# A change to a kernel

A Trainium2 kernel in Tile. Each change is traced through the code before it is run; then its result is given, and at the end why.

## The inputs

From the reference program:

~~~python
D_MODEL = 2048
BATCH = 1
SEQ = 256
DEPTH = 1
LRU_WIDTH = D_MODEL
LRU_HEADS = 16
LRU_HEAD_DIM = LRU_WIDTH // LRU_HEADS
CONV_W = 4
LRU_C = 8.0
HEAD_DIM = 128
N_Q_HEADS = 16
N_KV_HEADS = 4
GQA_GROUP = N_Q_HEADS // N_KV_HEADS
WINDOW = 128
ATTN_WIDTH = N_Q_HEADS * HEAD_DIM
KV_WIDTH = N_KV_HEADS * HEAD_DIM
N_BRANCHES = 2
C_IN = 2 * LRU_WIDTH + ATTN_WIDTH + 2 * KV_WIDTH + N_BRANCHES * D_MODEL
SPLITS = tuple(np.cumsum([LRU_WIDTH, LRU_WIDTH, ATTN_WIDTH, KV_WIDTH, KV_WIDTH]).tolist())
FFN_HIDDEN = int(math.ceil(8 * D_MODEL / 3 / 256) * 256)
N_MOD = 6
EPS = 1e-6
N_MIXERS = 3
GLA_HEADS = 4
GLA_DK = D_MODEL // 2
GLA_DV = D_MODEL
GLA_HK = GLA_DK // GLA_HEADS
GLA_HV = GLA_DV // GLA_HEADS
GLA_RANK = 16
GLA_TAU = 16.0
GLA_CHUNK = 64
GLA_IN = 2 * GLA_DK + 2 * GLA_DV + GLA_RANK
POOL_WINDOWS = (2, 4, 8, 16)
POOL_GROUPS = 4
POOL_GW = D_MODEL // POOL_GROUPS
DIFF_HEADS = 8
DIFF_HD = D_MODEL // DIFF_HEADS // 2
DIFF_VD = 2 * DIFF_HD
Q_BLOCK = 128
def setup_inputs(seed=0):
    out = dict(first_inputs(seed))
    for name, value in second_inputs(seed + 1).items():
        if name != "x":
            out[name + "_2"] = value
    return out
def setup_inputs(seed=0):
    import zlib
    import numpy as np
    out = dict(_drawn_inputs(seed))
    spreads = {}
    factors = {'norm1_g': 3.294,
     'b_in': 3.503,
     'conv_b': 4.308,
     'lru_ba': 8.0,
     'lru_bx': 8.0,
     'sinks': 5.418,
     'norm2_g': 3.482,
     'gla_g_norm_2': 6.731}
    for name, (base, spread) in spreads.items():
        noise = np.random.default_rng([zlib.crc32(name.encode()), seed]).standard_normal(out[name].shape)
        drawn = base * np.exp(spread * noise) if base else spread * noise
        out[name] = __import__('jax').numpy.asarray(drawn.astype(out[name].dtype))
    for name, factor in factors.items():
        out[name] = (out[name] * factor).astype(out[name].dtype)
    return out
~~~

## The kernel

This version passes the check below.

~~~python
from contextlib import ExitStack
import numpy as np
import concourse.bacc as bacc
import concourse.bass as bass
import concourse.tile as tile
from concourse import mybir
from concourse._compat import with_exitstack
from concourse.bass_utils import run_bass_kernel_spmd
F32 = mybir.dt.float32
F32R = mybir.dt.float32r
U8 = mybir.dt.uint8
AF = mybir.ActivationFunctionType
ALU = mybir.AluOpType
AX = mybir.AxisListType
P = 128
D = 2048
T = 256
NK = D // P
NG = NK // 4
EPS = 1e-6
PREP = 2000
SLOTS, MVS, RAWS, HIS, LOS = 24, 6, 3, 3, 3
NEG = -3.0e38
HEADS = 16
KVH = 4
FFN = 5632
FG = FFN // 512
GH = 4
LEVELS = (128, 64, 32, 16, 8, 4, 2, 1)
CONTIGUOUS = (slice(0, P), slice(P, 2 * P))
EVERY_SECOND = (slice(0, 256, 2), slice(1, 256, 2))
ORDERS = {"w_attn_out": EVERY_SECOND, "w_o": EVERY_SECOND, "w_ffn_out": EVERY_SECOND}
VEC = (
    ("c", 16), ("norm1_g", 16), ("b_in", 88), ("conv_w", 64), ("conv_b", 16),
    ("lru_ba", 16), ("lru_bx", 16), ("lru_lambda", 16), ("norm2_g", 16),
    ("final_g", 16), ("ng0", 16), ("ng1", 16), ("gla_b_a", 8),
    ("gla_g_norm", 4), ("ada_b", 96), ("sinks", 16),
)
VOFF = {}
_o = 0
for _n, _w in VEC:
    VOFF[_n] = _o
    _o += _w
NVEC = _o
@with_exitstack
def block_pair_kernel(ctx: ExitStack, tc: tile.TileContext, a: dict):
    nc = tc.nc
    const = ctx.enter_context(tc.tile_pool(name="const", bufs=1))
    xpool = ctx.enter_context(tc.tile_pool(name="xpool", bufs=1))
    act = ctx.enter_context(tc.tile_pool(name="act", bufs=SLOTS))
    small = ctx.enter_context(tc.tile_pool(name="small", bufs=2))
    mvw = ctx.enter_context(tc.tile_pool(name="mvw", bufs=MVS))
    rawp = ctx.enter_context(tc.tile_pool(name="rawp", bufs=RAWS))
    hip = ctx.enter_context(tc.tile_pool(name="hip", bufs=HIS))
    lop = ctx.enter_context(tc.tile_pool(name="lop", bufs=LOS))
    psum = ctx.enter_context(tc.tile_pool(name="psum", bufs=8, space=bass.MemoryType.PSUM))
    def slot(name, dtype=F32, shape=None):
        return act.tile(shape or [P, 4, T], dtype, tag="a", name=name)
    def bank(name, shape=None):
        return psum.tile(shape or [P, 512], F32, tag="m", name=name)
    def f32(ap):
        return ap.bitcast(F32)
    class Pair:
        def __init__(self, name):
            self.t = [slot(name, F32R, [P, 2, 2, T]) for _ in range(2)]
        def both(self, kk):
            return self.t[kk // 2][:, kk % 2, :, :]
        def hi(self, kk):
            return self.t[kk // 2][:, kk % 2, 0, :]
        def lo(self, kk):
            return self.t[kk // 2][:, kk % 2, 1, :]
        def his(self, b):
            return self.t[b][:, :, 0, :]
        def los(self, b):
            return self.t[b][:, :, 1, :]
    def halves(t):
        return [t[:, 0:2, :], t[:, 2:4, :]]
    vec = const.tile([P, NVEC], F32, name="vec")
    nc.sync.dma_start(vec, a["vec"])
    x = [xpool.tile([P, 4, T], F32, name=f"x{g}") for g in range(NG)]
    ident = const.tile([P, P], F32, name="ident")
    amask = const.tile([P, 384], F32, name="amask")
    lmask = const.tile([P, 8, P], U8, name="lmask")
    ones = const.tile([P, P], F32, name="ones")
    nc.vector.memset(ones, 1.0)
    onesd = const.tile([P, P], F32, name="onesd")
    nc.vector.memset(onesd, 1.0 / D)
    onesv = const.tile([P, P], F32, name="onesv")
    nc.vector.memset(onesv, 1.0 / 512)
    eps = const.tile([P, 1], F32, name="eps")
    nc.vector.memset(eps, EPS)
    def v(name, j=0, n=1):
        return vec[:, VOFF[name] + j:VOFF[name] + j + n]
    tasks = []
    clock = [0]
    steps = []
    credit = [0.0, 0.0]
    def advance(task):
        try:
            task[0] = clock[0] + next(task[1])
        except StopIteration:
            task[0] = None
            tasks.remove(task)
    def spawn(gen, delay=0):
        task = [clock[0] + delay, gen]
        tasks.append(task)
        return task
    def finish(*those):
        for task in those:
            while task[0] is not None:
                advance(task)
    def pump():
        clock[0] += 1
        for task in list(tasks):
            if task[0] is not None and task[0] <= clock[0]:
                advance(task)
        credit[0] += credit[1]
        while credit[0] >= 1.0 and steps:
            credit[0] -= 1.0
            steps.pop(0)()
    def load(ap):
        raw = rawp.tile([P, 4, 512], F32, tag="raw", name="raw")
        nc.sync.dma_start(raw, ap)
        return raw
    lead = [0]
    def split(ap):
        parts = []
        with tc.high_priority(offset=lead[0]):
            raw = load(ap)
            for b in range(2):
                rb = raw[:, 2 * b:2 * b + 2, :]
                hi = hip.tile([P, 2, 512], F32R, tag="hi", name="hi")
                nc.scalar.activation(hi, rb, AF.Copy)
                lo = lop.tile([P, 2, 512], F32R, tag="lo", name="lo")
                nc.vector.tensor_tensor(lo, rb, f32(hi), ALU.subtract)
                parts.append((hi, lo))
        return parts
    def accumulate(ps, ap, src, first, last, tokens=False):
        parts = split(ap)
        for kk in range(4):
            hi, lo = parts[kk // 2]
            wk = kk % 2
            fst, lst = first and kk == 0, last and kk == 3
            if tokens:
                for t in range(2):
                    tsl = slice(t * P, (t + 1) * P)
                    xh, xl = src.hi(kk)[:, tsl], src.lo(kk)[:, tsl]
                    nc.tensor.matmul(ps[t], xh, hi[:, wk, :], start=fst, stop=False)
                    nc.tensor.matmul(ps[t], xh, lo[:, wk, :], start=False, stop=False)
                    nc.tensor.matmul(ps[t], xl, hi[:, wk, :], start=False, stop=lst)
                continue
            for f in range(4):
                wsl = slice(f * P, (f + 1) * P)
                o = ps[f // 2][:, f % 2, :]
                nc.tensor.matmul(o, hi[:, wk, wsl], src.hi(kk), start=fst and f % 2 == 0,
                                 stop=False, skip_group_check=True)
                nc.tensor.matmul(o, hi[:, wk, wsl], src.lo(kk), start=False, stop=False,
                                 skip_group_check=True)
                nc.tensor.matmul(o, lo[:, wk, wsl], src.hi(kk), start=False, stop=lst,
                                 skip_group_check=True)
    def banks(name, tokens=False):
        return [bank(name, [P, 512] if tokens else [P, 2, T]) for _ in range(2)]
    def project(chunks, src, name, tokens=False):
        ps = banks(name, tokens)
        n = len(chunks)
        for c in range(n):
            accumulate(ps, chunks[c], src[c], c == 0, c == n - 1, tokens)
            if c < n - 1:
                pump()
        return ps
    def chunks_of(wname, g, ks=None):
        w = a[wname]
        return [w[g, k] for k in (range(w.shape[1]) if ks is None else ks)]
    def pairs_of(ps, ap, srcs, first, last, order=CONTIGUOUS):
        with tc.high_priority(offset=lead[0]):
            n = len(srcs)
            raw = rawp.tile([P, n, 4, 256], F32, tag="raw", name="raw")
            nc.sync.dma_start(raw, ap.rearrange("n p k f -> p n k f"))
            parts = []
            for b in range(n):
                hi = hip.tile([P, 4, 256], F32R, tag="hi", name="hi")
                nc.scalar.activation(hi, raw[:, b], AF.Copy)
                lo = lop.tile([P, 4, 256], F32R, tag="lo", name="lo")
                nc.vector.tensor_tensor(lo, raw[:, b], f32(hi), ALU.subtract)
                parts.append((hi, lo))
        for b in range(n):
            hi, lo = parts[b]
            for kk in range(4):
                fst, lst = first and b == 0 and kk == 0, last and b == n - 1 and kk == 3
                for f in range(2):
                    wsl = order[f]
                    nc.tensor.matmul(ps[f], hi[:, kk, wsl], srcs[b].both(kk), start=fst,
                                     stop=False, skip_group_check=True)
                    nc.tensor.matmul(ps[f][:, 1, :], lo[:, kk, wsl], srcs[b].hi(kk), start=False,
                                     stop=lst, skip_group_check=True)
    def features(wname, g, src, name, done, ks=None, before=None):
        w = a[wname]
        ks = list(range(w.shape[1]) if ks is None else ks)
        for s in range(2):
            ps = [bank(name, [P, 2, T]) for _ in range(2)]
            for c in range(0, len(ks), 2):
                part = ks[c:c + 2]
                for i in range(len(part)):
                    if before is not None:
                        before(c + i)
                pairs_of(ps, w[2 * g + s, part[0]:part[-1] + 1], src[c:c + 2], c == 0,
                         c + 2 >= len(ks),
                         ORDERS.get(wname, CONTIGUOUS))
                if c + 2 < len(ks):
                    pump()
            for i in range(2):
                done(2 * s + i, ps[i])
            if s == 0:
                pump()
    def joined(ps, out, bias=0.0):
        tmp = small.tile([P, T], F32, tag="tmp", name="tmp", bufs=3)
        nc.scalar.activation(tmp, ps[:, 1, :], AF.Identity, bias=bias)
        nc.vector.tensor_tensor(out, ps[:, 0, :], tmp, ALU.add)
    def into(o, boff=None):
        def done(f, ps):
            joined(ps, o[:, f, :], 0.0 if boff is None else v("b_in", boff + f))
        return done
    def split_act(src, name):
        p = Pair(name)
        for b, part in enumerate(halves(src)):
            nc.scalar.activation(p.his(b), part, AF.Copy)
            nc.vector.tensor_tensor(p.los(b), part, f32(p.his(b)), ALU.subtract)
        return p
    cact = const.tile([P, 16], F32, name="cact")
    nc.scalar.activation(cact, v("c", 0, 16), AF.Silu)
    mod = const.tile([P, 96], F32, name="mod")
    def matvec(srcs, col, width, done, queue=nc.gpsimd, row=False):
        state = {}
        def step(k):
            def run():
                w = mvw.tile([P, width], F32, tag="mvw", name="mvw")
                queue.dma_start(w, srcs[k])
                if k == 0:
                    state["acc"] = slot("mva", shape=[P, width])
                    nc.vector.tensor_scalar(state["acc"], w, col(0), None, ALU.mult)
                else:
                    nc.vector.scalar_tensor_tensor(state["acc"], w, col(k), state["acc"],
                                                   ALU.mult, ALU.add)
            return run
        def reduce():
            n = width // P
            ps = bank("mvp")
            if row:
                nc.tensor.matmul(ps[:, 0:width], ones, state["acc"], start=True, stop=True)
                done(ps[:, 0:width])
                return
            for f in range(n):
                nc.tensor.matmul(ps[:, f:f + 1], state["acc"][:, f * P:(f + 1) * P],
                                 ones[:, 0:1], start=True, stop=True)
            done(ps[:, 0:n])
        return [step(k) for k in range(NK)] + [reduce]
    def ada_steps(strip, queue=nc.gpsimd):
        def done(ps):
            if strip < 4:
                cols = ((16 + 4 * strip, 0, 4), (4 * strip, 4, 4))
            else:
                cols = ((8 * strip, 0, 8),)
            for j, p, n in cols:
                nc.vector.tensor_tensor(mod[:, j:j + n], ps[:, p:p + n], v("ada_b", j, n), ALU.add)
        return matvec([a["ada_w"][strip, k] for k in range(NK)], lambda k: cact[:, k:k + 1],
                      1024, done, queue)
    class SumSq:
        def __init__(self, name):
            self.acc = None
            self.name = name
        def add(self, xg, scales=None):
            sq = slot("sq")
            if scales is None:
                nc.scalar.activation(sq, xg, AF.Square)
            else:
                for f in range(4):
                    nc.scalar.activation(sq[:, f, :], xg[:, f, :], AF.Square,
                                         scale=scales[:, f:f + 1])
            nc.vector.tensor_tensor(sq[:, 0:2, :], sq[:, 0:2, :], sq[:, 2:4, :], ALU.add)
            if self.acc is None:
                self.acc = small.tile([P, 2, T], F32, tag="ssq", name=self.name)
                nc.vector.tensor_copy(self.acc, sq[:, 0:2, :])
            else:
                nc.vector.tensor_tensor(self.acc, self.acc, sq[:, 0:2, :], ALU.add)
        def mean(self, w):
            ps = bank(self.name + "p", [P, T])
            nc.tensor.matmul(ps, w, self.acc[:, 0, :], start=True, stop=False)
            nc.tensor.matmul(ps, w, self.acc[:, 1, :], start=False, stop=True)
            return ps
    def inv_rms(ms, name):
        std = small.tile([P, T], F32, tag="std", name=name + "s", bufs=1)
        nc.scalar.activation(std, ms, AF.Sqrt, bias=eps)
        inv = small.tile([P, T], F32, tag="inv", name=name)
        nc.vector.reciprocal(inv, std)
        return inv
    def normed(g, gain, inv, shift, name):
        t = slot(name + "t")
        p = Pair(name)
        for f in range(4):
            j = 4 * g + f
            sh = shift[:, j:j + 1]
            nc.vector.scalar_tensor_tensor(t[:, f, :], x[g][:, f, :], gain[:, j:j + 1], inv,
                                           ALU.mult, ALU.mult)
            nc.scalar.activation(p.hi(f), t[:, f, :], AF.Identity, bias=sh)
            nc.vector.scalar_tensor_tensor(p.lo(f), t[:, f, :], sh, f32(p.hi(f)),
                                           ALU.add, ALU.subtract)
        return p
    def gained(g, gain, name):
        p = Pair(name)
        for f in range(4):
            gj = gain[:, 4 * g + f:4 * g + f + 1]
            nc.scalar.activation(p.hi(f), x[g][:, f, :], AF.Copy, scale=gj)
            nc.vector.scalar_tensor_tensor(p.lo(f), x[g][:, f, :], gj, f32(p.hi(f)),
                                           ALU.mult, ALU.subtract)
        return p
    def by_token(inv, name):
        out = small.tile([P, 2], F32, tag="invp", name=name)
        ps = bank("tokps", [P, T])
        for t in range(2):
            nc.tensor.transpose(ps[:, t * P:(t + 1) * P], inv[:, t * P:(t + 1) * P], ident)
            nc.vector.tensor_copy(out[:, t:t + 1], ps[:, t * P:t * P + 1])
        return out
    def pair(ap):
        return ap.unsqueeze(1).to_broadcast([P, 2, T])
    def evac_bias(ps, name, boff, func=AF.Identity, out=None):
        o = slot(name) if out is None else out
        for f in range(4):
            nc.scalar.activation(o[:, f, :], ps[f // 2][:, f % 2, :], func,
                                 bias=v("b_in", boff + f))
        return o
    scale = float(P) ** -0.5
    kv = {}
    y_attn = [None] * KVH
    def attend(g, q):
        kT, vn = kv["k"], kv["v"]
        qT = evac_bias(halves(q), "qT", 32 + 4 * g, out=q)
        s0 = slot("s0", shape=[P, 4, P])
        s1 = slot("s1")
        for i in range(4):
            ps = bank("sps", [P, 384])
            nc.tensor.matmul(ps[:, 0:128], qT[:, i, 0:128], kT[:, g, 0:128], start=True, stop=True)
            nc.tensor.matmul(ps[:, 128:384], qT[:, i, 128:256], kT[:, g, :], start=True, stop=True)
            nc.vector.scalar_tensor_tensor(s0[:, i, :], ps[:, 0:128], scale, amask[:, 0:128],
                                           ALU.mult, ALU.add)
            nc.vector.scalar_tensor_tensor(s1[:, i, :], ps[:, 128:384], scale, amask[:, 128:384],
                                           ALU.mult, ALU.add)
            if i == 1:
                yield 1
        sink = v("sinks", 4 * g, 4)
        st = small.tile([P, 4, 8], F32, tag="st", name="st")
        mx, nm, es, dn = st[:, 0, :], st[:, 1, :], st[:, 2, :], st[:, 3, :]
        for b, sb in ((0, s0), (1, s1)):
            sl = slice(4 * b, 4 * b + 4)
            nc.vector.tensor_reduce(mx[:, sl], sb, AX.X, ALU.max)
            nc.vector.tensor_tensor(mx[:, sl], mx[:, sl], sink, ALU.max)
            nc.vector.tensor_tensor(es[:, sl], sink, mx[:, sl], ALU.subtract)
        nc.vector.tensor_scalar(nm, mx, -1.0, None, ALU.mult)
        nc.scalar.activation(es, es, AF.Exp)
        for b, sb in ((0, s0), (1, s1)):
            for i in range(4):
                nc.scalar.activation(sb[:, i, :], sb[:, i, :], AF.Exp,
                                     bias=nm[:, 4 * b + i:4 * b + i + 1])
        yield 1
        for b, sb in ((0, s0), (1, s1)):
            nc.vector.tensor_reduce(dn[:, 4 * b:4 * b + 4], sb, AX.X, ALU.add)
        nc.vector.tensor_tensor(dn, dn, es, ALU.add)
        nc.vector.reciprocal(dn, dn)
        for b, sb in ((0, s0), (1, s1)):
            for i in range(4):
                nc.vector.tensor_scalar(sb[:, i, :], sb[:, i, :], dn[:, 4 * b + i:4 * b + i + 1],
                                        None, ALU.mult)
        yield 2
        p0 = slot("p0", shape=[P, 512])
        p1 = slot("p1", shape=[P, 2, 512])
        for dst, sb, lo in ((p0, s0, 0), (p1[:, 0, :], s1, 0), (p1[:, 1, :], s1, 128)):
            tp = bank("tp")
            for i in range(4):
                nc.tensor.transpose(tp[:, i * P:(i + 1) * P], sb[:, i, lo:lo + 128], ident)
            nc.scalar.activation(dst, tp, AF.Copy)
        yield 1
        vg = slice(g * P, (g + 1) * P)
        o0 = bank("o0", [P, 4, P])
        nc.tensor.matmul(o0, vn[:, 0, vg], p0, start=True, stop=True)
        o1 = bank("o1", [P, 4, P])
        nc.tensor.matmul(o1, vn[:, 0, vg], p1[:, 0, :], start=True, stop=False)
        nc.tensor.matmul(o1, vn[:, 1, vg], p1[:, 1, :], start=False, stop=True)
        y = Pair("ya")
        for b, o in ((0, o0), (1, o1)):
            sl = slice(b * P, (b + 1) * P)
            for w in range(2):
                ow = o[:, 2 * w:2 * w + 2, :]
                nc.scalar.activation(y.his(w)[:, :, sl], ow, AF.Copy)
                nc.vector.tensor_tensor(y.los(w)[:, :, sl], ow, f32(y.his(w)[:, :, sl]),
                                        ALU.subtract)
        y_attn[g] = y
    gain1 = const.tile([P, 16], F32, name="gain1")
    shift1 = mod[:, 0:16]
    first = ada_steps(0, nc.sync)
    for st in first[:10]:
        st()
    for g in range(NG):
        nc.sync.dma_start(x[g], a["xT"][g])
    for st in first[10:]:
        st()
    ssq = SumSq("ss1")
    for g in range(NG):
        ssq.add(x[g])
    inv1 = inv_rms(ssq.mean(onesd), "inv1")
    h = []
    def next_h():
        q = len(h)
        sl = slice(4 * q, 4 * q + 4)
        nc.vector.scalar_tensor_tensor(gain1[:, sl], mod[:, 16 + 4 * q:20 + 4 * q], 1.0,
                                       v("norm1_g", 4 * q, 4), ALU.add, ALU.mult)
        h.append(normed(q, gain1, inv1, shift1, "h"))
    next_h()
    nc.sync.dma_start(ident, a["ident"])
    nc.sync.dma_start(amask, a["amask"])
    bv = slot("bv", shape=[P, 512])
    nc.sync.dma_start(bv, a["bv"])
    held, one, two, three = (12, 13), (8, 9, 10), (11, 18, 19), (20, 21)
    plan = (
        [(g, (0,)) for g in held + one + two],
        [(g, (1,)) for g in held + two] + [(g, (0, 1)) for g in three],
        [(g, (2,)) for g in held] + [(g, (1, 2)) for g in one],
        [(g, (3,)) for g in held + one] + [(g, (2, 3)) for g in two + three],
    )
    early = {}
    def place(g):
        return g - 8 if g < 14 else g - 12
    ga = {}
    attn = []
    for q in range(NG):
        ahead = ada_steps(q + 1) if q < NG - 1 else []
        count = sum(len(ks) for _, ks in plan[q])
        share = -(-len(ahead) // (count - 1))
        for g, ks in plan[q]:
            tok = g == 13
            if g in held:
                if q == 0:
                    early[g] = banks(f"e{g}", tok)
                ps = early[g]
            else:
                ps = banks("part")
            for k in ks:
                if g in held:
                    accumulate(ps, a["w_in"][place(g), k], h[k], k == 0, k == NG - 1, tok)
                else:
                    accumulate(ps, a["w_in"][place(g), k], h[k], k == ks[0], k == ks[-1])
                for st in ahead[:share]:
                    st()
                if ahead and len(ahead) <= share:
                    next_h()
                ahead = ahead[share:]
                lead[0] = PREP
                if q == NG - 1 and k < ks[-1]:
                    pump()
            if g not in held:
                fresh = g not in early
                if fresh:
                    early[g] = slot(f"e{g}")
                for b, part in enumerate(halves(early[g])):
                    if fresh:
                        nc.scalar.activation(part, ps[b], AF.Copy)
                    else:
                        nc.vector.tensor_tensor(part, ps[b], part, ALU.add)
                ps = halves(early[g])
            if q == NG - 1:
                if g == 12:
                    kv["k"] = evac_bias(ps, "kT", 48)
                elif g == 13:
                    kv["v"] = slot("vn", shape=[P, 2, 512])
                    for t in range(2):
                        nc.vector.tensor_tensor(kv["v"][:, t, :], ps[t], bv, ALU.add)
                elif g < 12:
                    attn.append(spawn(attend(g - 8, early[g]), 1 + 2 * (g - 8)))
                else:
                    ga[g - 18] = evac_bias(ps, "ga", 72 + 4 * (g - 18), AF.Sigmoid,
                                           early[g])
                pump()
    for strip in (4, 5, 8, 9, 6, 7):
        steps += ada_steps(strip, nc.sync)
    credit[1] = 1.1
    finish(attn[0])
    z = []
    for f in range(NG):
        ao = slot("ao")
        features("w_attn_out", f, y_attn, "aops", into(ao), None,
                 lambda c: finish(attn[c]))
        nc.vector.tensor_tensor(ga[f], ga[f], ao, ALU.mult)
        z.append(ga[f])
        pump()
    lam = v("lru_lambda", 0, 16)
    c8 = const.tile([P, 16], F32, name="c8")
    nc8 = const.tile([P, 16], F32, name="nc8")
    la = const.tile([P, 16], F32, name="la")
    lb = const.tile([P, 16], F32, name="lb")
    ly = const.tile([P, 16], F32, name="ly")
    nc.scalar.activation(la, lam, AF.Abs)
    nc.scalar.activation(la, la, AF.Exp, scale=-1.0)
    nc.vector.tensor_scalar(lb, la, 2.0, None, ALU.add)
    nc.vector.reciprocal(lb, lb)
    nc.vector.tensor_tensor(la, la, lb, ALU.mult)
    nc.vector.tensor_tensor(ly, la, la, ALU.mult)
    nc.vector.memset(lb, 1.0 / 17)
    for n in (15, 13, 11, 9, 7, 5, 3, 1):
        nc.vector.tensor_tensor(lb, lb, ly, ALU.mult)
        nc.vector.tensor_scalar(lb, lb, 1.0 / n, None, ALU.add)
    nc.vector.tensor_tensor(lb, lb, la, ALU.mult)
    nc.vector.tensor_scalar(la, lam, -1.0, 0.0, ALU.mult, ALU.max)
    nc.vector.scalar_tensor_tensor(la, lb, 2.0, la, ALU.mult, ALU.add)
    nc.vector.tensor_scalar(c8, la, -8.0, None, ALU.mult)
    nc.vector.tensor_scalar(nc8, la, 8.0, None, ALU.mult)
    y_lru = [None] * NG
    gelu = {}
    def recur(g, u):
        lw = slot("lw", shape=[P, 4, 2, P])
        nc.sync.dma_start(lw, a["lru_w"][g])
        uc = slot("uc")
        for i in range(4):
            j = 4 * g + i
            nc.scalar.activation(uc[:, i, :], u[:, i, :], AF.Identity, bias=v("conv_b", j),
                                 scale=v("conv_w", 48 + j))
            for k in (2, 1, 0):
                s = 3 - k
                nc.vector.scalar_tensor_tensor(uc[:, i, s:], u[:, i, 0:T - s],
                                               v("conv_w", 16 * k + j), uc[:, i, s:],
                                               ALU.mult, ALU.add)
        yield 1
        r = slot("r")
        ig = slot("ig")
        for i in range(4):
            j = 4 * g + i
            ps = bank("rps", [P, 2, T])
            nc.tensor.matmul(ps[:, 0, :], lw[:, i, 0, :], uc[:, i, :], start=True, stop=True)
            nc.tensor.matmul(ps[:, 1, :], lw[:, i, 1, :], uc[:, i, :], start=True, stop=True)
            nc.scalar.activation(r[:, i, :], ps[:, 0, :], AF.Sigmoid, bias=v("lru_ba", j))
            nc.scalar.activation(ig[:, i, :], ps[:, 1, :], AF.Sigmoid, bias=v("lru_bx", j))
        yield 1
        nc.vector.tensor_tensor(ig, ig, uc, ALU.mult)
        av = slot("av")
        for i in range(4):
            j = 4 * g + i
            nc.scalar.activation(av[:, i, :], r[:, i, :], AF.Exp, scale=c8[:, j:j + 1])
            nc.scalar.activation(r[:, i, :], r[:, i, :], AF.Tanh, scale=nc8[:, j:j + 1])
        aa = slot("aa")
        nc.scalar.activation(aa, av, AF.Square)
        yield 1
        nc.vector.scalar_tensor_tensor(r, aa, 1.0, r, ALU.add, ALU.mult)
        nc.scalar.activation(r, r, AF.Sqrt)
        yield 1
        nc.vector.tensor_tensor(ig, ig, r, ALU.mult)
        for i in range(4):
            nc.vector.tensor_tensor_scan(r[:, i, :], av[:, i, :], ig[:, i, :], 0.0,
                                         ALU.mult, ALU.add)
        while g not in gelu:
            yield 1
        ge = gelu.pop(g)
        nc.vector.tensor_tensor(ge, ge, r, ALU.mult)
        y_lru[g] = split_act(ge, "yr")
    credit[1] = 1.0
    rec = []
    for g in range(NG):
        u = slot("u")
        features("w_in_f", g, h, "ups", into(u, 4 * g))
        rec.append(spawn(recur(g, u)))
        pump()
        ge = slot("ge")
        features("w_in_f", 4 + g, h, "gps", into(ge, 16 + 4 * g))
        nc.scalar.activation(ge, ge, AF.Gelu_apprx_tanh)
        gelu[g] = ge
        pump()
    credit[1] = 1.4
    for f in range(NG):
        gl = slot("gl")
        features("w_in_f", 8 + f, h, "glps", into(gl, 56 + 4 * f))
        nc.scalar.activation(gl, gl, AF.Sigmoid)
        pump()
        if f == 0:
            finish(*rec)
        lo = slot("lo_")
        features("w_lru_out", f, y_lru, "lops", into(lo))
        nc.vector.tensor_tensor(gl, gl, lo, ALU.mult)
        nc.vector.tensor_tensor(z[f], z[f], gl, ALU.add)
        pump()
    merged = [split_act(z[f], "m") for f in range(NG)]
    while steps:
        steps.pop(0)()
    gain2 = const.tile([P, 16], F32, name="gain2")
    nc.vector.scalar_tensor_tensor(gain2, mod[:, 64:80], 1.0, v("norm2_g", 0, 16),
                                   ALU.add, ALU.mult)
    shift2 = mod[:, 48:64]
    fb = slot("fb", shape=[P, 512])
    steps += matvec([a["w_ffn_in"][0, k // 4][:, k % 4, :] for k in range(NK)],
                    lambda k: shift2[:, k:k + 1], 512, lambda ps: nc.vector.tensor_copy(fb, ps), nc.sync,
                    True)
    credit[0], credit[1] = 0.0, 1.3
    def residual(f, mcol):
        def done(i, ps):
            j = mcol + 4 * f + i
            for half in (1, 0):
                nc.vector.scalar_tensor_tensor(x[f][:, i, :], ps[:, half, :], mod[:, j:j + 1],
                                               x[f][:, i, :], ALU.mult, ALU.add)
        return done
    ssq = SumSq("ss2")
    gx = []
    for f in range(NG):
        features("w_o", f, merged, "wops", residual(f, 32))
        gx.append(gained(f, gain2, "gx"))
        ssq.add(x[f])
        pump()
    while steps:
        steps.pop(0)()
    def turned(sv):
        p = Pair("hid")
        yield p
        for b in range(2):
            tp = bank("tps", [P, 2, T])
            for i in range(2):
                f = 2 * b + i
                for t in range(2):
                    nc.tensor.transpose(tp[:, i, t * P:(t + 1) * P], sv[:, t, f * P:(f + 1) * P],
                                        ident)
            nc.scalar.activation(p.his(b), tp, AF.Copy)
            nc.vector.tensor_tensor(p.los(b), tp, f32(p.his(b)), ALU.subtract)
    def swiglu(w_out, gate, up, residual_of, update):
        for n, half in enumerate((range(0, 6), range(6, FG))):
            hid, turns = [], []
            for j in half:
                sg = gate(j)
                pump()
                gen = turned(up(sg, j))
                hid.append(next(gen))
                turns.append(spawn(gen, 1))
                pump()
            for f in range(NG):
                features(w_out, f, hid, "fops", residual_of(f), list(half),
                         lambda c: finish(turns[c]))
                update(n, f)
                pump()
    h2 = [None] * NG
    norm2 = {}
    def second_norm():
        yield 1
        norm2["inv"] = inv_rms(ssq.mean(onesd), "inv2")
        yield 1
        norm2["invp"] = by_token(norm2["inv"], "invp2")
        for g in range(NG):
            h2[g] = normed(g, gain2, norm2["inv"], shift2, "h")
            if g % 2:
                yield 1
    norm_task = spawn(second_norm())
    def gate1(j):
        sg = slot("sg", shape=[P, 2, 512])
        ps = project(chunks_of("w_ffn_in", j), gx if j == 0 else h2, "fgps", True)
        if j == 0:
            finish(norm_task)
            for t in range(2):
                nc.vector.scalar_tensor_tensor(sg[:, t, :], ps[t], norm2["invp"][:, t:t + 1],
                                               fb, ALU.mult, ALU.add)
            nc.scalar.activation(sg, sg, AF.Silu)
        else:
            for t in range(2):
                nc.scalar.activation(sg[:, t, :], ps[t], AF.Silu)
        return sg
    def up1(sg, j):
        ps = project(chunks_of("w_ffn_in", FG + j), h2, "fups", True)
        for t in range(2):
            nc.vector.tensor_tensor(sg[:, t, :], ps[t], sg[:, t, :], ALU.mult)
        return sg
    steps += ada_steps(10, nc.sync) + ada_steps(11, nc.sync)
    credit[0], credit[1] = -6.0, 0.9
    ss_a = SumSq("ss3")
    ss_b = SumSq("ss4")
    gain3 = const.tile([P, 16], F32, name="gain3")
    nc.vector.tensor_tensor(gain3, v("final_g", 0, 16), v("ng0", 0, 16), ALU.mult)
    h = []
    def update1(n, f):
        if n == 1:
            h.append(gained(f, gain3, "h"))
            ss_a.add(x[f])
            ss_b.add(x[f], v("final_g", 4 * f, 4))
    swiglu("w_ffn_out", gate1, up1, lambda f: residual(f, 80), update1)
    tok = const.tile([P, T], F32, name="tok")
    tokp = []
    tokb = pair(tok)
    def two_norms():
        inv3 = inv_rms(ss_a.mean(onesd), "inv3")
        pb = ss_b.mean(onesd)
        yield 1
        ms4 = small.tile([P, T], F32, tag="ms4", name="ms4", bufs=1)
        nc.vector.tensor_tensor(ms4, pb, inv3, ALU.mult)
        nc.vector.tensor_tensor(ms4, ms4, inv3, ALU.mult)
        inv4 = inv_rms(ms4, "inv4")
        nc.vector.tensor_tensor(tok, inv4, inv3, ALU.mult)
        yield 1
        tokp.append(by_token(tok, "tokp"))
        for g in range(NG):
            yield 1
            for i in range(4):
                nc.vector.scalar_tensor_tensor(x[g][:, i, :], x[g][:, i, :],
                                               v("final_g", 4 * g + i), inv3,
                                               ALU.mult, ALU.mult)
    spawn(two_norms(), 2)
    war = small.tile([P, 16, 16], F32, tag="war", name="war", bufs=1)
    nc.sync.dma_start(war, a["gla_w_lr"])
    warh = small.tile([P, 16, 16], F32R, tag="warh", name="warh", bufs=1)
    nc.scalar.activation(warh, war, AF.Copy)
    warl = small.tile([P, 16, 16], F32R, tag="warl", name="warl", bufs=1)
    nc.vector.tensor_tensor(warl, war, f32(warh), ALU.subtract)
    lmask_f = slot("lmask_f", shape=[P, 8, P])
    nc.sync.dma_start(lmask_f, a["lmask"])
    nc.vector.tensor_copy(lmask, lmask_f)
    wa2 = slot("wa2", shape=[16, 1024])
    nc.sync.dma_start(wa2, a["gla_w_a2"])
    bsum = [None, None]
    def decays():
        ps = bank("lrps", [16, T])
        for k in range(NK):
            hk, kk = h[k // 4], k % 4
            nc.tensor.matmul(ps, warh[:, k, :], hk.hi(kk), start=k == 0, stop=False)
            nc.tensor.matmul(ps, warh[:, k, :], hk.lo(kk), start=False, stop=False)
            nc.tensor.matmul(ps, warl[:, k, :], hk.hi(kk), start=False, stop=k == NK - 1)
        alr = small.tile([16, T], F32, tag="alr", name="alr", bufs=1)
        nc.vector.tensor_tensor(alr, ps, tok[0:16, :], ALU.mult)
        yield 1
        for g in range(2):
            mn = slot("mn")
            e = slot("e")
            for i in range(4):
                j = 4 * g + i
                ps = bank("aps", [P, T])
                nc.tensor.matmul(ps, wa2[:, j * P:(j + 1) * P], alr, start=True, stop=True)
                nc.vector.tensor_scalar(mn[:, i, :], ps, v("gla_b_a", j), 0.0, ALU.add, ALU.min)
                nc.scalar.activation(e[:, i, :], ps, AF.Abs, bias=v("gla_b_a", j))
            nc.scalar.activation(e, e, AF.Exp, scale=-1.0)
            nc.scalar.activation(e, e, AF.Ln, bias=1.0)
            yield 1
            nc.vector.tensor_tensor(mn, mn, e, ALU.subtract)
            for i in range(4):
                nc.vector.tensor_tensor_scan(e[:, i, :], ones[:, 0:1].to_broadcast([P, T]),
                                             mn[:, i, :], 0.0, ALU.mult, ALU.add)
            bsum[g] = e
    sc = {}
    sx = {}
    def levels(g, kt, qt):
        for hd in (2 * g, 2 * g + 1):
            both = slot("sc", shape=[P, 3, P])
            sc[hd], sx[hd] = both[:, 0:2, :], both[:, 2, :]
            nc.vector.memset(sc[hd], 0.0)
        for lv, half in enumerate(LEVELS + (0,)):
            if half:
                bb = bsum[g].rearrange("p f (n w) -> p (f n) w", w=2 * half)
                d = slot("d")
                nc.vector.tensor_tensor(
                    d.rearrange("p f (n w) -> p (f n) w", w=2 * half), bb,
                    bb[:, :, half - 1:half].to_broadcast([P, 4 * T // (2 * half), 2 * half]),
                    ALU.subtract)
                nc.scalar.activation(d, d, AF.Abs)
                nc.scalar.activation(d, d, AF.Exp, scale=-1.0 / 16)
                yield 1
                ke = slot("ke")
                nc.vector.tensor_tensor(ke, kt, d, ALU.mult)
                qe = slot("qe")
                nc.vector.tensor_tensor(qe, qt, d, ALU.mult)
                yield 1
            else:
                ke, qe = kt, qt
            for w in range(2):
                hd = 2 * g + w
                if half == 128:
                    ps = bank("xps", [P, P])
                    for i in range(2):
                        nc.tensor.matmul(ps, ke[:, 2 * w + i, 0:128], qe[:, 2 * w + i, 128:256],
                                         start=i == 0, stop=i == 1)
                    nc.vector.tensor_copy(sx[hd], ps)
                    continue
                ps = bank("lps", [P, 2, P])
                for b in range(2):
                    sl = slice(b * P, (b + 1) * P)
                    for i in range(2):
                        nc.tensor.matmul(ps[:, b, :], ke[:, 2 * w + i, sl], qe[:, 2 * w + i, sl],
                                         start=i == 0, stop=i == 1)
                for b in range(2):
                    nc.vector.copy_predicated(sc[hd][:, b, :], lmask[:, lv - 1, :], ps[:, b, :])
    credit[1] = 0.0
    kt, qt = [], []
    lev = []
    for g in range(2):
        kg = slot("gk")
        features("gla_w_f", 2 + g, h, "gkps", into(kg))
        if g == 0:
            dec = spawn(decays(), 1)
        for part in halves(kg):
            nc.vector.tensor_tensor(part, part, tokb, ALU.mult)
        pump()
        qg = slot("gq")
        features("gla_w_f", g, h, "gqps", into(qg))
        for part in halves(qg):
            nc.vector.scalar_tensor_tensor(part, part, float(256) ** -0.5, tokb,
                                           ALU.mult, ALU.mult)
        pump()
        if g == 0:
            finish(dec)
        lev.append(spawn(levels(g, kg, qg)))
    vt = []
    for hd in range(GH):
        vg = slot("gv", shape=[P, 2, 512])
        ps = project(chunks_of("gla_w_v", hd), h, "gvps", True)
        for t in range(2):
            nc.scalar.activation(vg[:, t, :], ps[t], AF.Copy, scale=tokp[0][:, t:t + 1])
        vt.append(vg)
        pump()
    srs = {}
    y_gla = [None] * GH
    def mix(hd):
        finish(lev[hd // 2])
        o = slot("go")
        for c in range(2):
            ps = bank("gops", [P, 2, T])
            for i in range(2):
                vs = slice((2 * c + i) * P, (2 * c + i + 1) * P)
                nc.tensor.matmul(ps[:, i, 0:128], vt[hd][:, 0, vs], sc[hd][:, 0, :],
                                 start=True, stop=True)
                nc.tensor.matmul(ps[:, i, 128:256], vt[hd][:, 0, vs], sx[hd],
                                 start=True, stop=False)
                nc.tensor.matmul(ps[:, i, 128:256], vt[hd][:, 1, vs], sc[hd][:, 1, :],
                                 start=False, stop=True)
            nc.scalar.activation(o[:, 2 * c:2 * c + 2, :], ps, AF.Copy)
        ss = SumSq("gss")
        ss.add(o)
        yield 1
        inv = inv_rms(ss.mean(onesv), "ginv")
        yield 1
        for i in range(4):
            nc.vector.scalar_tensor_tensor(o[:, i, :], o[:, i, :], v("gla_g_norm", i), inv,
                                           ALU.mult, ALU.mult)
        while hd not in srs:
            yield 1
        nc.vector.tensor_tensor(o, o, srs.pop(hd), ALU.mult)
        y_gla[hd] = split_act(o, "yg")
    mixes = [spawn(mix(0)), spawn(mix(1), 1)]
    for hd in range(GH):
        sr = slot("sr")
        features("gla_w_f", 4 + hd, h, "grps", into(sr))
        for part in halves(sr):
            nc.vector.tensor_tensor(part, part, tokb, ALU.mult)
        nc.scalar.activation(sr, sr, AF.Silu)
        srs[hd] = sr
        if hd == 1:
            mixes += [spawn(mix(2)), spawn(mix(3), 1)]
        pump()
    ssq = SumSq("ss5")
    h2 = []
    finish(mixes[0])
    def added(f):
        def done(i, ps):
            for half in (1, 0):
                nc.vector.tensor_tensor(x[f][:, i, :], ps[:, half, :], x[f][:, i, :], ALU.add)
        return done
    for f in range(NG):
        features("gla_w_out", f, y_gla, "ggps", added(f), None, lambda c: finish(mixes[c]))
        h2.append(gained(f, v("ng1", 0, 16), "h"))
        ssq.add(x[f])
        pump()
    norm5 = {}
    def last_norm():
        inv = inv_rms(ssq.mean(onesd), "inv5")
        yield 1
        norm5["inv"] = by_token(inv, "invp5")
    norm_task = spawn(last_norm(), 2)
    def gate2(j):
        sg = slot("sg", shape=[P, 2, 512])
        ps = project(chunks_of("ffn_w_gu", j), h2, "fgps", True)
        finish(norm_task)
        for t in range(2):
            nc.scalar.activation(sg[:, t, :], ps[t], AF.Silu, scale=norm5["inv"][:, t:t + 1])
        return sg
    def up2(sg, j):
        ps = project(chunks_of("ffn_w_gu", FG + j), h2, "fups", True)
        for t in range(2):
            nc.vector.scalar_tensor_tensor(sg[:, t, :], ps[t], norm5["inv"][:, t:t + 1],
                                           sg[:, t, :], ALU.mult, ALU.mult)
        return sg
    def update2(n, f):
        if n == 1:
            nc.sync.dma_start(a["out"][f], x[f])
    swiglu("ffn_w_down", gate2, up2, added, update2)
def _pack(w):
    k, m = w.shape
    return np.ascontiguousarray(
        w.reshape(k // 512, 4, P, m // 512, 512).transpose(3, 0, 2, 1, 4))
def _pack_f(w, order=CONTIGUOUS):
    k, m = w.shape
    at = np.concatenate([np.arange(256)[sl] for sl in order])
    column = np.empty(256, np.int64)
    column[at] = np.arange(256)
    w = w.reshape(k, m // 256, 256)[:, :, column]
    return np.ascontiguousarray(
        w.reshape(k // 512, 4, P, m // 256, 256).transpose(3, 0, 2, 1, 4))
def _ada_strips(w):
    strips = [np.concatenate([w[:, D + 512 * q:D + 512 * (q + 1)], w[:, 512 * q:512 * (q + 1)]],
                             axis=1) for q in range(NG)]
    strips += [w[:, 1024 * n:1024 * (n + 1)] for n in range(4, 12)]
    return np.ascontiguousarray(np.stack(strips).reshape(12, NK, P, 1024))
def _cols(vv):
    return np.asarray(vv).reshape(-1, P).T
def _attention_mask():
    i = np.arange(P)[:, None]
    j = np.arange(P)[None, :]
    m = np.concatenate([j <= i, j > i, j <= i], axis=1)
    return np.where(m, np.float32(0), np.float32(NEG)).astype(np.float32)
def _level_masks():
    s = np.arange(P)[:, None]
    t = np.arange(P)[None, :]
    out = []
    for half in LEVELS[1:]:
        w = 2 * half
        out.append((s // w == t // w) & (s % w < half) & (t % w >= half))
    out.append(s == t)
    return np.ascontiguousarray(np.stack(out, axis=1).astype(np.float32))
def kernel(x, c, ada_w, ada_b, norm1_g, w_in, b_in, conv_w, conv_b, lru_wa, lru_ba, lru_wx,
           lru_bx, lru_lambda, sinks, w_lru_out, w_attn_out, w_o, norm2_g, w_ffn_in, w_ffn_out,
           final_g, norm_g_2, gla_w_in_2, gla_w_a2_2, gla_b_a_2, gla_g_norm_2, gla_w_out_2,
           ffn_w_gu_2, ffn_w_down_2, **_unused):
    def A(t):
        return np.asarray(t)
    vecs = {
        "c": _cols(A(c)[0]), "norm1_g": _cols(A(norm1_g)[0]), "b_in": _cols(A(b_in)[0]),
        "conv_w": _cols(A(conv_w)[0].reshape(-1)), "conv_b": _cols(A(conv_b)[0]),
        "lru_ba": _cols(A(lru_ba)[0]), "lru_bx": _cols(A(lru_bx)[0]),
        "lru_lambda": _cols(A(lru_lambda)[0]), "norm2_g": _cols(A(norm2_g)[0]),
        "final_g": _cols(A(final_g)), "ng0": _cols(A(norm_g_2)[0, 0]),
        "ng1": _cols(A(norm_g_2)[0, 1]), "gla_b_a": _cols(A(gla_b_a_2)[0]),
        "gla_g_norm": _cols(A(gla_g_norm_2)[0]), "ada_b": _cols(A(ada_b)[0]),
        "sinks": np.broadcast_to(A(sinks)[0][None, :], (P, HEADS)),
    }
    gw = A(gla_w_in_2)[0]
    wi = A(w_in)[0]
    arrays = {
        "vec": np.ascontiguousarray(np.concatenate([vecs[n] for n, _ in VEC], axis=1)),
        "xT": np.ascontiguousarray(A(x)[0].T.reshape(NG, 4, P, T).transpose(0, 2, 1, 3)),
        "ident": np.eye(P, dtype=np.float32),
        "amask": _attention_mask(),
        "lmask": _level_masks(),
        "bv": np.ascontiguousarray(np.broadcast_to(A(b_in)[0][None, 6656:7168], (P, 512))),
        "ada_w": _ada_strips(A(ada_w)[0]),
        "w_in": _pack(np.concatenate([wi[:, 4096:7168], wi[:, 9216:]], axis=1)),
        "w_in_f": _pack_f(np.concatenate([wi[:, :4096], wi[:, 7168:9216]], axis=1)),
        "lru_w": np.ascontiguousarray(
            np.stack([A(lru_wa)[0], A(lru_wx)[0]], axis=1)
            .reshape(NG, 4, 2, P, P).transpose(0, 3, 1, 2, 4)),
        "w_lru_out": _pack_f(A(w_lru_out)[0]),
        "w_attn_out": _pack_f(A(w_attn_out)[0], ORDERS["w_attn_out"]),
        "w_o": _pack_f(A(w_o)[0], ORDERS["w_o"]),
        "w_ffn_in": _pack(A(w_ffn_in)[0]),
        "w_ffn_out": _pack_f(A(w_ffn_out)[0], ORDERS["w_ffn_out"]),
        "gla_w_f": _pack_f(np.concatenate([gw[:, :2048], gw[:, 4096:6144]], axis=1)),
        "gla_w_v": _pack(gw[:, 2048:4096]),
        "gla_w_lr": np.ascontiguousarray(gw[:, 6144:].reshape(NK, P, 16).transpose(1, 0, 2)),
        "gla_w_a2": np.ascontiguousarray(A(gla_w_a2_2)[0]),
        "gla_w_out": _pack_f(A(gla_w_out_2)[0]),
        "ffn_w_gu": _pack(A(ffn_w_gu_2)[0]),
        "ffn_w_down": _pack_f(A(ffn_w_down_2)[0]),
    }
    nc = bacc.Bacc("TRN2", target_bir_lowering=False, num_devices=1)
    aps = {
        n: nc.dram_tensor(n, t.shape, mybir.dt.from_np(t.dtype), kind="ExternalInput").ap()
        for n, t in arrays.items()
    }
    aps["out"] = nc.dram_tensor("out", (NG, P, 4, T), F32, kind="ExternalOutput").ap()
    with tile.TileContext(nc) as tc:
        block_pair_kernel(tc, aps)
    nc.finalize()
    r = run_bass_kernel_spmd(nc, [arrays], core_ids=[0])
    o = np.asarray(r.results[0]["out"])
    return np.ascontiguousarray(o.transpose(0, 2, 1, 3).reshape(D, T).T).reshape(1, T, D)
~~~

## The check

Each version is built for the chip and then run in the instruction-level simulator with its race detector on. The run must end, and the outputs must be finite and agree with the reference within bounds. A version can fail by a data race, a semaphore race, a deadlock, NaN or inf, wrong values, a read of memory that it has not written, or a refusal by the build. The simulator fills memory that was never written with NaN and refuses most reads of bytes that still belong to an earlier tile. Tile gives a tile its slot at its first write; tiles of one tag take their slots in the order in which the code first writes them, while other ready work may be reordered; a deadlock over slots is found when the kernel is built. The race detector takes semaphore waits and drains, with what follows from them, as order. Queue order serves between TensorE's matmuls and transposes, except in the row-tile case below; on another engine it does not order a compute instruction's write after an earlier compute instruction's read, whatever the distance. It also counts as data races, when nothing orders them, two engines on one PSUM bank and 32-partition quadrant, reads included; two matmuls from different row tiles of one tiling mode into one bank and quadrant; and two Pool instructions in which different Q7 cores both read or both write the same 16 partitions, the cores being counted from each operand's start partition. A wait on an engine's compute instruction covers its earlier compute instructions. Most reads of SBUF or PSUM bytes last written under another tensor's name are refused, padding included.

## Change 1, to the kernel above

~~~diff
--- before.py
+++ after.py
@@ -29,7 +29,8 @@
 LEVELS = (128, 64, 32, 16, 8, 4, 2, 1)
 CONTIGUOUS = (slice(0, P), slice(P, 2 * P))
 EVERY_SECOND = (slice(0, 256, 2), slice(1, 256, 2))
-ORDERS = {"w_attn_out": EVERY_SECOND, "w_o": EVERY_SECOND, "w_ffn_out": EVERY_SECOND}
+ORDERS = {"w_lru_out": EVERY_SECOND, "ffn_w_down": EVERY_SECOND}
+DOWNWARDS = ("w_lru_out", "w_ffn_out", "ffn_w_down", "gla_w_out")
 VEC = (
     ("c", 16), ("norm1_g", 16), ("b_in", 88), ("conv_w", 64), ("conv_b", 16),
     ("lru_ba", 16), ("lru_bx", 16), ("lru_lambda", 16), ("norm2_g", 16),
@@ -171,7 +172,7 @@
     def chunks_of(wname, g, ks=None):
         w = a[wname]
         return [w[g, k] for k in (range(w.shape[1]) if ks is None else ks)]
-    def pairs_of(ps, ap, srcs, first, last, order=CONTIGUOUS):
+    def pairs_of(ps, ap, srcs, first, last, order=CONTIGUOUS, down=False):
         with tc.high_priority(offset=lead[0]):
             n = len(srcs)
             raw = rawp.tile([P, n, 4, 256], F32, tag="raw", name="raw")
@@ -189,10 +190,15 @@
                 fst, lst = first and b == 0 and kk == 0, last and b == n - 1 and kk == 3
                 for f in range(2):
                     wsl = order[f]
-                    nc.tensor.matmul(ps[f], hi[:, kk, wsl], srcs[b].both(kk), start=fst,
-                                     stop=False, skip_group_check=True)
-                    nc.tensor.matmul(ps[f][:, 1, :], lo[:, kk, wsl], srcs[b].hi(kk), start=False,
-                                     stop=lst, skip_group_check=True)
+                    o, both, one = ps[f], srcs[b].both(kk), srcs[b].hi(kk)
+                    cross = o[:, 1, :]
+                    if down:
+                        o, both = o[:, ::-1, ::-1], both[:, ::-1, ::-1]
+                        cross, one = cross[:, ::-1], one[:, ::-1]
+                    nc.tensor.matmul(o, hi[:, kk, wsl], both, start=fst, stop=False,
+                                     skip_group_check=True)
+                    nc.tensor.matmul(cross, lo[:, kk, wsl], one, start=False, stop=lst,
+                                     skip_group_check=True)
     def features(wname, g, src, name, done, ks=None, before=None):
         w = a[wname]
         ks = list(range(w.shape[1]) if ks is None else ks)
@@ -205,7 +211,7 @@
                         before(c + i)
                 pairs_of(ps, w[2 * g + s, part[0]:part[-1] + 1], src[c:c + 2], c == 0,
                          c + 2 >= len(ks),
-                         ORDERS.get(wname, CONTIGUOUS))
+                         ORDERS.get(wname, CONTIGUOUS), wname in DOWNWARDS)
                 if c + 2 < len(ks):
                     pump()
             for i in range(2):
@@ -950,18 +956,18 @@
         "lru_w": np.ascontiguousarray(
             np.stack([A(lru_wa)[0], A(lru_wx)[0]], axis=1)
             .reshape(NG, 4, 2, P, P).transpose(0, 3, 1, 2, 4)),
-        "w_lru_out": _pack_f(A(w_lru_out)[0]),
-        "w_attn_out": _pack_f(A(w_attn_out)[0], ORDERS["w_attn_out"]),
-        "w_o": _pack_f(A(w_o)[0], ORDERS["w_o"]),
+        "w_lru_out": _pack_f(A(w_lru_out)[0], ORDERS["w_lru_out"]),
+        "w_attn_out": _pack_f(A(w_attn_out)[0]),
+        "w_o": _pack_f(A(w_o)[0]),
         "w_ffn_in": _pack(A(w_ffn_in)[0]),
-        "w_ffn_out": _pack_f(A(w_ffn_out)[0], ORDERS["w_ffn_out"]),
+        "w_ffn_out": _pack_f(A(w_ffn_out)[0]),
         "gla_w_f": _pack_f(np.concatenate([gw[:, :2048], gw[:, 4096:6144]], axis=1)),
         "gla_w_v": _pack(gw[:, 2048:4096]),
         "gla_w_lr": np.ascontiguousarray(gw[:, 6144:].reshape(NK, P, 16).transpose(1, 0, 2)),
         "gla_w_a2": np.ascontiguousarray(A(gla_w_a2_2)[0]),
         "gla_w_out": _pack_f(A(gla_w_out_2)[0]),
         "ffn_w_gu": _pack(A(ffn_w_gu_2)[0]),
-        "ffn_w_down": _pack_f(A(ffn_w_down_2)[0]),
+        "ffn_w_down": _pack_f(A(ffn_w_down_2)[0], ORDERS["ffn_w_down"]),
     }
     nc = bacc.Bacc("TRN2", target_bir_lowering=False, num_devices=1)
     aps = {
~~~

### Trace

Step 1. The hunks in order.
- Constants: `ORDERS` now names `w_lru_out` and `ffn_w_down`. A new tuple `DOWNWARDS` names `w_lru_out`, `w_ffn_out`, `ffn_w_down`, `gla_w_out`.
- `pairs_of` signature: a new parameter `down=False`.
- `pairs_of` body: the two matmuls take the names `o`, `both`, `cross`, `one`. With `down` these are reversed views of the PSUM bank (tag "m") and of the `Pair` tile (tag "a").
- `features`: passes `wname in DOWNWARDS`.
- `kernel`: five `_pack_f` calls gain or lose an order. Array shapes stay the same.
- No pool, tag, tile shape, DMA or buffer count changes.

Step 2. Do the host order and device order still agree, array by array? The device takes `ORDERS.get(wname, CONTIGUOUS)`.
- `w_lru_out`: host `ORDERS["w_lru_out"]`, device EVERY_SECOND.
- `w_attn_out`, `w_o`, `w_ffn_out`: host default CONTIGUOUS, and the device lookup misses, so CONTIGUOUS.
- `ffn_w_down`: host EVERY_SECOND, device EVERY_SECOND.
- `gla_w_out`, `gla_w_f`, `w_in_f`: CONTIGUOUS on both sides.

No lookup of a removed key such as `ORDERS["w_o"]` remains, so no KeyError follows. The string passed in the second block is `swiglu("ffn_w_down", ...)`, which equals the key.

Step 3. Does EVERY_SECOND give the right columns? In `_pack_f`, `at` is 0,2,...,254,1,3,...,255 and `column[at] = np.arange(256)`. Thus column[0]=0, column[2]=1, column[254]=127, column[1]=128, column[255]=255. Packed position p holds original column `column[p]`. For f=0 the device reads `hi[:, kk, 0:256:2]`, which is original 0..127. For f=1 it reads positions 1,3,...,255, which is 128..255. Output `ps[0]` then goes to `done(2 * s, ...)` and `ps[1]` to `done(2 * s + 1, ...)`, in natural order. The stationary operand has 128 columns at element step 2, last index 255 of 256, so it is inside the row.

Step 4. What do the views address when `down` is true? `ps[f]` is [P, 2, 256]. `o[:, ::-1, ::-1]` starts at element 511 with steps -256 and -1, counts 2 and 256. It ends at 511-256-255 = 0. The moving operand `srcs[b].both(kk)` is `self.t[kk // 2][:, kk % 2, :, :]`, also [P, 2, 256].
- For kk=0 the base is 0, the start 511, the end 0.
- For kk=1 the base is 512, the start 1023, the end 512.
- For kk=3 the tile is t[1] with base 512, the same range.

Stream position n reads moving element 511-n and writes output column 511-n. Each column of a matmul depends only on its own moving column, so column c still gets the product for moving column c. The double reversal cancels.

Step 5. Is `cross` taken from the right half? A likely slip would be to index `[:, 1, :]` after the reversal, which would select half 0. The code sets `cross = o[:, 1, :]` before `if down:` rebinds `o`, so it is elements 256..511. Then `cross[:, ::-1]` starts at 511 and ends at 256. `one` is `srcs[b].hi(kk)`, 256 elements of half 0 of the source, reversed from 255 to 0. Column 511-n gets source token 255-n, so tokens match. Half 1 therefore sums hi·lo plus lo·hi, and half 0 sums hi·hi. Were the cross term in half 0 instead, the sum of halves would be unchanged anyway, since `joined`, `residual` and `added` add both.

Step 6. Accumulation flags. For the first trip, b=0, kk=0, `start=fst` is true on the whole-bank matmul for each f. The Trainium skill's PSUM page says that `first_mm` clears the whole 2 KiB bank containing the output's start address over the quadrants written. The start is now element 511, byte 2044 of the same bank, which is the last word. All 512 columns are overwritten and their bits set. The cross matmul with `start=False` then adds to half 1. A middle trip, b=1, kk=2, has `fst` false and adds to both. The last trip has `stop=lst` on the cross matmul. With half = range(6, 11) there are five sources: parts of 2, 2 and 1. The third part has n=1, so `b == n - 1` at b=0 and `last` from c+2 = 6 >= 5. `first` is c == 0 only, so there is one clear per bank. The two banks f=0 and f=1 are separate tiles, so neither clear touches the other.

Step 7. Operand legality. The output is F32 in PSUM, 512 columns, one bank. Moving is 512 F32R columns, at the stated maximum. Start addresses are multiples of 4 bytes. Dim 0 still steps one partition with positive direction, since only the two later dims are reversed. Do negative steps exist for later dims? The SBUF page records measured accesses with a backward step, and the TensorE page allows a stationary column step down to -1,023. Here the outer step is -256 and the inner -1, which fit a 16-bit field. For TensorE's PSUM output the Trainium skill does not state a measured backward step; it only says non-contiguous patterns are slow. These words remain adjacent in descending order. The slicing syntax `::-1` on a view is left to the builder, whose code is not printed. No printed line refuses it.

Step 8. Do dependencies cover the same bytes? The reversed view covers exactly 0..511 of the bank, the same set that `joined` reads as `ps[:, 1, :]` and `ps[:, 0, :]`. Readers are ACT and DVE after the last matmul, and Tile orders them by bank. The two consecutive matmuls on one bank both start at partition 0 with K=128, so they are the same row tile, and TensorE order serves. Each `Pair` is written whole by `his`/`los`, or by `hi(f)`/`lo(f)` for f 0..3, before use. `before(c + i)` still calls `finish(turns[c])` or `finish(mixes[c])` ahead of `pairs_of`, and `finish(*rec)` precedes the `w_lru_out` call.

Step 9. Names. `one` is also assigned in the enclosing function as `held, one, two, three`. Inside `pairs_of` it is assigned locally, so it shadows the tuple and leaves `plan` alone. `both` and `o` are local likewise; the `both` in `levels` is another function's. `DOWNWARDS` is module level. `srcs[b].both(kk)` is an attribute, unaffected by the local name.

Step 10. Slots and scheduling. The counts of raw, hi, lo and bank tiles, and the order of first writes, are as before: no allocation line changed and the first write of each bank is still the kk=0 matmul of its f. No new hold or wait appears.

Step 11. Weighing. The packings match, both sides of every matmul are reversed together, and the bank clear and coverage are unchanged. The riskiest new access is the reversed PSUM output `o[:, ::-1, ::-1]`. It is closed by `both[:, ::-1, ::-1]` on the same line, and `cross = o[:, 1, :]` stands before the rebinding. What remains is whether the builder takes a negative step in a matmul operand, which no printed line denies. The forecast is that the version passes.

Verdict before the run: it passes the check (chance of passing: 77 in 100).

### Result

The version passed the check. It also gave the right result on a Trainium2 chip.

## Why change 1 passed

A near version was refused by the build:

~~~text
AssertionError: matmul: the stationary operand (lhsT) lowers to [[1024, 128], [-1, 128]], whose free dimension has a negative step; the compiler back end reads the stationary operand back to front, so lhsT cannot be reversed (the compiler back end: "RHS AP cannot have negative stride")
  line 974, in kernel: block_pair_kernel(tc, aps)
  line 583, in block_pair_kernel: features("w_lru_out", f, y_lru, "lops", into(lo))
  line 207, in features: pairs_of(ps, w[2 * g + s, part[0]:part[-1] + 1], src[c:c + 2], c == 0,
  line 193, in pairs_of: nc.tensor.matmul(ps[f], hi[:, kk, wsl], srcs[b].both(kk), start=fst,
~~~

From that version to this one (the hunks that bear on the fault; 2 others are left out):

~~~diff
--- before.py
+++ after.py
@@ -29,7 +29,7 @@
 LEVELS = (128, 64, 32, 16, 8, 4, 2, 1)
 CONTIGUOUS = (slice(0, P), slice(P, 2 * P))
-BACKWARDS = (slice(P - 1, None, -1), slice(2 * P - 1, P - 1, -1))
-EVERY_SECOND_BACKWARDS = (slice(254, None, -2), slice(255, None, -2))
-ORDERS = {"w_lru_out": BACKWARDS, "w_ffn_out": BACKWARDS, "gla_w_out": EVERY_SECOND_BACKWARDS, "ffn_w_down": EVERY_SECOND_BACKWARDS}
+EVERY_SECOND = (slice(0, 256, 2), slice(1, 256, 2))
+ORDERS = {"w_lru_out": EVERY_SECOND, "ffn_w_down": EVERY_SECOND}
+DOWNWARDS = ("w_lru_out", "w_ffn_out", "ffn_w_down", "gla_w_out")
 VEC = (
     ("c", 16), ("norm1_g", 16), ("b_in", 88), ("conv_w", 64), ("conv_b", 16),
@@ -191,8 +191,13 @@
                 for f in range(2):
                     wsl = order[f]
-                    nc.tensor.matmul(ps[f], hi[:, kk, wsl], srcs[b].both(kk), start=fst,
-                                     stop=False, skip_group_check=True)
-                    nc.tensor.matmul(ps[f][:, 1, :], lo[:, kk, wsl], srcs[b].hi(kk), start=False,
-                                     stop=lst, skip_group_check=True)
+                    o, both, one = ps[f], srcs[b].both(kk), srcs[b].hi(kk)
+                    cross = o[:, 1, :]
+                    if down:
+                        o, both = o[:, ::-1, ::-1], both[:, ::-1, ::-1]
+                        cross, one = cross[:, ::-1], one[:, ::-1]
+                    nc.tensor.matmul(o, hi[:, kk, wsl], both, start=fst, stop=False,
+                                     skip_group_check=True)
+                    nc.tensor.matmul(cross, lo[:, kk, wsl], one, start=False, stop=lst,
+                                     skip_group_check=True)
     def features(wname, g, src, name, done, ks=None, before=None):
         w = a[wname]
@@ -207,5 +212,5 @@
                 pairs_of(ps, w[2 * g + s, part[0]:part[-1] + 1], src[c:c + 2], c == 0,
                          c + 2 >= len(ks),
-                         ORDERS.get(wname, CONTIGUOUS))
+                         ORDERS.get(wname, CONTIGUOUS), wname in DOWNWARDS)
                 if c + 2 < len(ks):
                     pump()
~~~

The likeliest break was the new backward traversal. The rule against it comes from the message: the stationary operand `lhsT` may not have a negative step in its free dimension. The near version put the reversal in `ORDERS`, as `BACKWARDS = (slice(P - 1, None, -1), ...)`. `wsl = order[f]` carried it into `hi[:, kk, wsl]`. At the `w_lru_out` call the build refused it as `[[1024, 128], [-1, 128]]`: a row of 4 × 256 = 1024 elements, then step -1.

Here `EVERY_SECOND` keeps the stationary step at +2. The reversal sits in `o, both = o[:, ::-1, ::-1], both[:, ::-1, ::-1]` and `cross, one = cross[:, ::-1], one[:, ::-1]`, that is, on output and moving operand only. Both sides reverse together, so moving element 511-n still lands in output column 511-n, and in the cross matmul source token 255-n lands in token 255-n of half 1. `cross = o[:, 1, :]` is taken before `o` is rebound, so it stays elements 256 to 511. `start=fst` still clears the one bank that holds element 511.

For the two keys in `ORDERS`, `_pack_f(..., ORDERS[...])` and `ORDERS.get(wname, CONTIGUOUS)` agree; other weights are contiguous on both sides.

The trace in hindsight. The forecast was right. Steps 4 to 6 decided it: paired reversal, the right half for the cross term, and the bank clear. Step 3 kept the stationary step at 2 but did not test its sign against a rule. Step 7 is false in "the TensorE page allows a stationary column step down to -1,023": that range is a condition for Fast Weight Load, and the message refuses a stationary step of -1. Step 7 thus missed the rule that separates the two versions. Its doubt whether the builder takes `::-1` rested on unprinted code. The result settles it for the moving operand and the PSUM output, in the build, the simulator and one right result on the chip.

To carry over. When a change walks a matmul's columns backwards, check which operand carries the negative step: the build refuses it in the free dimension of `lhsT`, while here the moving operand and the PSUM output took it, reversed together.
